# A change to a kernel

A Trainium2 kernel in Tile. Each change is traced through the code before it is run; then its result is given, and at the end why.

## The inputs

From the reference program:

~~~python
D_MODEL = 1024
BATCH = 1
SEQ = 256
DEPTH = 2
HEAD_DIM = 64
GDN_WIDTH = 3 * D_MODEL // 8
CONV_WIDTH = D_MODEL // 4
FOX_WIDTH = D_MODEL - GDN_WIDTH - CONV_WIDTH
MIX_WIDTH = GDN_WIDTH + CONV_WIDTH + FOX_WIDTH
GDN_HEADS = GDN_WIDTH // HEAD_DIM
FOX_HEADS = FOX_WIDTH // HEAD_DIM
GDN_SHORT_CONV = 4
GDN_CHUNK = 64
CONV_KERNEL = 31
FOX_BLOCK = 128
FFN_DENSE = ((8 * D_MODEL // 3 + 127) // 128) * 128
N_EXPERTS = 8
TOP_K = 2
FFN_EXPERT = 7 * D_MODEL // 2
MOE_BLOCK = 128
N_DENSE = (DEPTH + 1) // 2
N_MOE = DEPTH // 2
DEEPNORM_ALPHA = (2 * DEPTH) ** 0.25
DEEPNORM_BETA = (8 * DEPTH) ** -0.25
LN_EPS = 1e-5
NORM_EPS = 1e-6
IN_SIZES = (GDN_WIDTH, GDN_WIDTH, GDN_WIDTH, GDN_HEADS, GDN_HEADS, GDN_WIDTH,
            2 * CONV_WIDTH,
            FOX_WIDTH, FOX_WIDTH, FOX_WIDTH, FOX_HEADS)
IN_COLS = sum(IN_SIZES)
kernel_name = 'hybrid_gdn_conformer_fox_moe_deepnorm'
~~~

The reference program's inputs, by name, type and shape:

~~~text
x: float32 [1, 256, 1024]
w_in: float32 [2, 1024, 3218]
mix_scale: float32 [2, 1024]
w_out: float32 [2, 1024, 1024]
gdn_conv_w: float32 [2, 4, 1152]
gdn_a_log: float32 [2, 6]
gdn_dt_bias: float32 [2, 6]
gdn_norm_w: float32 [2, 64]
cnv_dw_w: float32 [2, 31, 256]
cnv_dw_b: float32 [2, 256]
cnv_ln_g: float32 [2, 256]
cnv_ln_b: float32 [2, 256]
fox_f_bias: float32 [2, 6]
ln_mix_g: float32 [2, 1024]
ln_mix_b: float32 [2, 1024]
ln_ffn_g: float32 [2, 1024]
ln_ffn_b: float32 [2, 1024]
ffn_w1: float32 [1, 1024, 2816]
ffn_w3: float32 [1, 1024, 2816]
ffn_w2: float32 [1, 2816, 1024]
moe_router: float32 [1, 1024, 8]
moe_w1: float32 [1, 8, 1024, 3584]
moe_w3: float32 [1, 8, 1024, 3584]
moe_w2: float32 [1, 8, 3584, 1024]
~~~

## The kernel

This version passes the check below. Parts that the changes do not touch are left out, as marked.

~~~python
from contextlib import ExitStack, nullcontext
import concourse.bass as bass
import concourse.tile as tile
from concourse import mybir
from concourse._compat import with_exitstack
F32 = mybir.dt.float32
F32R = mybir.dt.float32r
I32 = mybir.dt.int32
AF = mybir.ActivationFunctionType
OP = mybir.AluOpType
AX = mybir.AxisListType
PSUM = bass.MemoryType.PSUM
D = 1024
SEQ = 256
# ... lines 15 to 22 left out
FFN_EXPERT = 3584
NE = 8
# ... lines 25 to 31 left out
@with_exitstack
def tile_hybrid_decoder(ctx: ExitStack, tc: tile.TileContext, x_in, w_in, mix_scale, w_out, gdn_conv_w,
                        gdn_a_log, gdn_dt_bias, gdn_norm_w, cnv_dw_w, cnv_dw_b, cnv_ln_g, cnv_ln_b,
                        fox_f_bias, ln_mix_g, ln_mix_b, ln_ffn_g, ln_ffn_b, ffn_w1, ffn_w3, ffn_w2,
                        moe_router, moe_w1, moe_w3, moe_w2, out):
    nc = tc.nc
    V, S, G, T = nc.vector, nc.scalar, nc.gpsimd, nc.tensor
# ... lines 39 to 45 stand in the diff
        stack = ctx.enter_context(ExitStack())
        wp["more"] = stack.enter_context(tc.tile_pool(name=name, bufs=1, side="right", reuse_waits="tile"))
        wp["stack"] = stack
    def fewer_weights():
        wp["stack"].close()
        wp["more"] = None
    iot = mcst.tile([128, 128], F32, name="iot")
    G.iota(iot, pattern=[[1, 128]], base=0, channel_multiplier=-1, allow_small_or_imprecise_dtypes=True)
    ident = cst.tile([128, 128], F32, name="ident")
    V.tensor_scalar(ident, iot, 0.0, None, op0=OP.is_equal)
    upper = mcst.tile([128, 128], F32, name="upper")
    V.tensor_scalar(upper, iot, 0.0, None, op0=OP.is_ge)
    supper = cst.tile([128, 128], F32R, name="supper")
    V.tensor_scalar(supper, iot, 0.0, None, op0=OP.is_gt)
# ... lines 60 to 77 left out
    V.tensor_scalar(up64, jp, 0.0, None, op0=OP.is_ge)
    V.tensor_scalar(id64, jp, 0.0, None, op0=OP.is_equal)
    V.tensor_scalar(msk_dt, up64, 2.0 * BIG, -BIG, op0=OP.mult, op1=OP.add)
    ci = tmp.tile([128, 64], I32, name="ci")
    ri = tmp.tile([128, 64], I32, name="ri")
    G.iota(ci, pattern=[[1, 64]], base=0, channel_multiplier=0)
    G.iota(ri, pattern=[[0, 64]], base=0, channel_multiplier=1)
    V.tensor_scalar(ri, ri, 63, None, op0=OP.bitwise_and)
    V.tensor_tensor(ri, ri, ci, op=OP.bitwise_xor)
# ... lines 87 to 89 left out
    V.tensor_scalar(xlo_, jp, 0.0, None, op0=OP.is_lt)
    V.tensor_mul(xlo_, xlo_, xr)
    lvl = []
    for k in range(6):
# ... lines 94 to 96 left out
        lvl.append(m)
    lvl0t = mcst.tile([128, 64], F32, name="lvl0t")
    V.tensor_scalar(lvl0t, jp, 0.0, None, op0=OP.is_gt)
    V.tensor_mul(lvl0t, lvl0t, xr)
    V.tensor_scalar(lvl0t, lvl0t, 1.0, None, op0=OP.is_equal)
    tmp_stack.close()
# ... lines 103 to 108 left out
    xt = cst.tile([128, NB, D], F32, name="xt")
    for b in range(NB):
        nc.sync.dma_start(xt[:, b, :], x_in[0, b * 128:(b + 1) * 128, :])
    par, small = [], []
    for l in range(2):
        pt = mcst.tile([128, 128], F32, name=f"par{l}")
        sm = mcst.tile([128, 18], F32, name=f"small{l}")
        par.append(pt)
        small.append(sm)
    rt = cst.tile([128, 8, NE], F32, name="rt")
    def load_params(l, q_small):
        q = nc.gpsimd
        rows = mcst.tile([R_ROWS, 128], F32, name="rows", tag="rows", bufs=1)
        for i, t in enumerate((gdn_a_log, gdn_dt_bias, fox_f_bias)):
            q_small.dma_start(small[l][:, 6 * i:6 * i + 6],
                              bass.AP(tensor=t.tensor, offset=t.offset + l * H, ap=[[0, 128], [1, H]]))
        q.dma_start(rows[R_C4:R_C31], gdn_conv_w[l].rearrange("k (i c) -> (k i) c", c=128))
        q.dma_start(rows[R_C31:R_CB], cnv_dw_w[l].rearrange("k (i c) -> (k i) c", c=128))
        q.dma_start(rows[R_CB:R_LG], cnv_dw_b[l].rearrange("(i c) -> i c", c=128))
        q.dma_start(rows[R_LG:R_LB], cnv_ln_g[l].rearrange("(i c) -> i c", c=128))
        q.dma_start(rows[R_LB:R_MS], cnv_ln_b[l].rearrange("(i c) -> i c", c=128))
        q.dma_start(rows[R_MS:R_NW], mix_scale[l].rearrange("(i c) -> i c", c=128))
        for s in range(2):
            q.dma_start(rows[R_NW:R_ROWS, 64 * s:64 * s + 64], gdn_norm_w[l].rearrange("(o c) -> o c", o=1))
        return rows
    def turn_params(l, rows, p):
        T.transpose(p[:, :R_ROWS], rows, ident[:R_ROWS, :R_ROWS])
# ... lines 136 to 140 left out
    def bcast_row(dst, src_row):
        nc.gpsimd.dma_start(dst, bass.AP(tensor=src_row.tensor, offset=src_row.offset, ap=[[0, 128], [1, D]]))
    rows_ = [load_params(0, nc.sync), None]
    def split(src, hi, lo):
        S.activation(hi, src, AF.Copy)
        return V.tensor_sub(lo, src, hi.bitcast(F32))
    def stage(src, a, b, which=None, into=None):
        if which is None:
            which = ("base", "more")[wp["n"] % 2] if wp["more"] else "base"
            wp["n"] += 1
        t = into
        if t is None:
            t = wp[which].tile([128, 2048], F32, name="w", tag="w", bufs=WB[0])
        t = t[:, :a * b].rearrange("p (a b) -> p a b", a=a)
# ... lines 155 to 160 stand in the diff
        for name, n in (("whi", WB[1]), ("wlo", WB[2])):
            if wp["small"] and m <= 1024:
                t = wp["small"].tile([128, 1024], F32R, name=name, tag=name, bufs=1)
            else:
                t = wp[which].tile([128, 2048], F32R, name=name, tag=name, bufs=n)
            r.append(t[:, :m].rearrange("p (a b) -> p a b", a=w.shape[1]))
        d = 2 if w.shape[1] == 2 else 1
        h = w.shape[d] // 2
# ... lines 169 to 174 stand in the diff
    def mm3(o, terms, first, last, wide):
        n = len(terms)
        for i, (a, b) in enumerate(terms):
            T.matmul(o, a[0], b[0], start=first and i == 0, stop=False)
            if wide:
                T.matmul(o, a[1], b[0], start=False, stop=False)
            else:
                T.matmul(o, a[0], b[1], start=False, stop=False)
        for i, (a, b) in enumerate(terms):
            if wide:
                m = T.matmul(o, a[0], b[1], start=False, stop=last and i == n - 1)
            else:
                m = T.matmul(o, a[1], b[0], start=False, stop=last and i == n - 1)
        return m
    def rsqrt_small(dst, src, n, eps, scale, pool):
        m = V.tensor_scalar(dst, src, scale, eps, op0=OP.mult, op1=OP.add)
        G.tensor_tensor(dst, dst, mhalf[:, :n], op=OP.pow)
# ... lines 192 to 195 left out
    xhl = [cst.tile([128, 8, SEQ], F32R, name=n) for n in ("xth", "xtl")]
    def transpose_x(b, mk):
        for g in range(2):
            p = mk()
            for j in range(4):
                k = 4 * g + j
                T.transpose(p[:, j * 128:(j + 1) * 128], xt[:, b, k * 128:(k + 1) * 128], ident)
            pv = p.rearrange("p (j t) -> p j t", j=4)
            hi = xhl[0][:, 4 * g:4 * g + 4, b * 128:(b + 1) * 128]
            lo = xhl[1][:, 4 * g:4 * g + 4, b * 128:(b + 1) * 128]
            S.activation(hi, pv, AF.Copy)
            marks["x"] = V.tensor_sub(lo, pv, hi.bitcast(F32))
    def layer_norm_block(b, y, gam, bet, lp):
        xb = xt[:, b, :]
        r = lp.tile([128, D], F32, name="lnr", tag="lnr", bufs=2) if y else xb
        for h, yy in enumerate(y or ()):
            V.scalar_tensor_tensor(r[:, 512 * h:512 * h + 512], xb[:, 512 * h:512 * h + 512], ALPHA, yy,
                                   op0=OP.mult, op1=OP.add)
# ... lines 214 to 220 left out
        for h in range(2):
            c = slice(512 * h, 512 * h + 512)
            V.scalar_tensor_tensor(r[:, c], r[:, c], mv[:, 0:1], gam[:, c], op0=OP.subtract, op1=OP.mult)
            last = V.scalar_tensor_tensor(xb[:, c], r[:, c], rs, bet[:, c], op0=OP.mult, op1=OP.add)
        return last
    def mixer(l):
        W = w_in[l].rearrange("(j p) c -> p j c", p=128)
        P = par[l]
        if wp["more"]:
            fewer_weights()
        with ExitStack() as es:
# ... lines 232 to 235 left out
            wp["small"] = gp
            def columns(c0, n):
                return load(W[:, :, c0:c0 + n], 8, n)
# ... lines 239 to 248 left out
            def put_mixed(i, t, src, f):
                hi, lo = mix[0][:, i, t], mix[1][:, i, t]
# ... lines 251 to 381 left out
            def normed(cvs, name, factor, mul=None):
# ... lines 383 to 385 left out
                for i in range(3):
                    hs = slice(2 * i, 2 * i + 2)
# ... lines 388 to 396 left out
                for i in range(3):
                    hs = slice(2 * i, 2 * i + 2)
# ... lines 399 to 421 left out
            def in_chunk(b, left, name):
                p = g1(), g1()
                for h in range(H):
                    hp, i = h % 2, h // 2
                    hs = slice(64 * hp, 64 * hp + 64)
# ... lines 427 to 564 left out
            def fox_heads(tiles):
                for i in tiles:
# ... lines 567 to 572 left out
                    for hp in range(2):
                        h = 2 * i + hp
                        hs = slice(64 * hp, 64 * hp + 64)
                        nb = gp.tile([128, 384], F32, name="nb", tag="nb", bufs=3)
# ... lines 577 to 593 left out
                        pt = f1()
# ... lines 595 to 609 left out
            def recurrence():
# ... lines 611 to 631 left out
                for b in range(NB):
# ... lines 633 to 635 left out
                    for c in range(2):
# ... lines 637 to 640 left out
                        else:
                            pve, pvo = g1(), g1()
                            for h in range(H):
                                hp, i = h % 2, h // 2
                                hs = slice(64 * hp, 64 * hp + 64)
# ... lines 646 to 651 left out
                            for h in range(H):
                                hp, i = h % 2, h // 2
                                hs = slice(64 * hp, 64 * hp + 64)
# ... lines 655 to 724 left out
            done = None
            def out_proj(k, b):
# ... lines 727 to 729 left out
                hi, lo = wo[k]
                for hf in range(2):
                    cc = slice(512 * hf, 512 * hf + 512)
# ... lines 733 to 743 left out
            with after("norm"):
# ... lines 745 to 749 left out
                if l == 1:
                    with after("xT"):
                        for b in range(NB):
                            split(xt[:, b, :], xh[:, b, :], xl[:, b, :])
    xh, xl = [t.rearrange("p a b -> p (a b)").rearrange("p (b d) -> p b d", b=NB) for t in xhl]
    logits = cst.tile([128, NB, NE], F32, name="logits")
    def route(b, mk, lp):
        xT = lp.tile([128, 8, 128], F32, name="xT", tag="xT", bufs=2)
        for g in range(2):
            p = mk()
            for j in range(4):
                k = 4 * g + j
                T.transpose(p[:, 128 * j:128 * j + 128], xt[:, b, 128 * k:128 * k + 128], ident)
            pv = p.rearrange("p (j t) -> p j t", j=4)
            marks["xT"] = S.activation(xT[:, 4 * g:4 * g + 4, :], pv, AF.Copy)
        p = mk()
        for j in range(8):
            T.matmul(p[:, :NE], xT[:, j, :], rt[:, j, :], start=(j == 0), stop=(j == 7))
        V.tensor_copy(logits[:, b, :], p[:, :NE])
    def dense_ffn(l):
# ... lines 770 to 773 left out
        with ExitStack() as es:
            gp = es.enter_context(tc.tile_pool(name="ffn", bufs=1, reuse_waits="tile"))
            ps = es.enter_context(tc.tile_pool(name="fps", bufs=1, space=PSUM, reuse_waits="tile"))
            gam = gp.tile([128, D], F32, name="gam")
            bta = gp.tile([128, D], F32, name="bta")
            bcast_row(gam, ln_ffn_g[l])
            bcast_row(bta, ln_ffn_b[l])
            py = [[ps.tile([128, 512], F32, name="py", tag="py", bufs=4) for hf in range(2)] for b in range(NB)]
            nf = FFN_DENSE // 128
            def down(w2, hs, g, bs=range(NB)):
                for b in bs:
                    t = slice(b * 128, b * 128 + 128)
                    for hf in range(2):
                        cc = slice(512 * hf, 512 * hf + 512)
                        mm3(py[b][hf], [((hh[:, t], hl[:, t]), (w2[0][:, a, cc], w2[1][:, a, cc]))
                                        for a, (hh, hl) in enumerate(hs)], g == 0, g == nf // 2 - 1, True)
            pend = None
            for g in range(nf // 2):
                with after("x") if g == 1 else nullcontext():
                    w1, w3 = [load(w[:, :, 256 * g:256 * g + 256], 8, 256, None if g else "more") for w in (W1, W3)]
                hs = []
                for a in range(2):
                    ph = ps.tile([128, 2, SEQ], F32, name="ph", tag="ph", bufs=4)
                    for m, w in ((0, w1), (1, w3)):
                        mm3(ph[:, m, :], [((w[0][:, j, a * 128:a * 128 + 128], w[1][:, j, a * 128:a * 128 + 128]),
                                           (xhl[0][:, j, :], xhl[1][:, j, :])) for j in range(8)], True, True, False)
                    h = gp.tile([128, SEQ], F32, name="h", tag="h", bufs=3)
                    S.activation(h, ph[:, 0, :], AF.Silu)
                    V.tensor_mul(h, h, ph[:, 1, :])
                    hh = gp.tile([128, SEQ], F32R, name="hh", tag="hh", bufs=5)
                    hl = gp.tile([128, SEQ], F32R, name="hl", tag="hl", bufs=5)
                    split(h, hh, hl)
                    hs.append((hh, hl))
                if pend and g < nf // 2 - 1:
                    down(*pend)
                    pend = None
                with after("x") if g == 0 else nullcontext():
                    w2 = load(W2[:, 2 * g:2 * g + 2, :], 2, D)
                last, pend = pend, (w2, hs, g)
            n = None
            for b in range(NB):
                for pd in (last, pend):
                    down(*pd, [b])
                with tc.issue_after(n.ins) if n else nullcontext():
                    n = layer_norm_block(b, py[b], gam, bta, gp)
            marks["norm"] = n
            with after("norm"):
                for b in range(NB):
# ... lines 822 to 827 stand in the diff
            def t1():
                return ps.tile([128, 512], F32, name="t1", tag="t1", bufs=2)
            experts = {0: 0}
            order_i = gp.tile([128, 2 * NE + 1], I32, name="order_i")
            class Job:
                def __init__(self, k, n, base=0):
                    self.k, self.n, self.base = k, n, base
                    self.x = None
                def rows(self, w):
                    if self.k not in experts:
                        experts[self.k] = nc.values_load(
                            order_i[0:1, self.k:self.k + 1], engines=[mybir.EngineType.SP], min_val=0, max_val=NE - 1,
                            skip_runtime_bounds_check_because="a rank of 8 experts")
                    e = experts[self.k]
                    w = w[li, e:e + 1] if isinstance(e, int) else w[li, bass.ds(e, 1)]
                    return w.rearrange("o (j p) f -> p (o j) f", p=128)
                def ys(self):
                    return [ps.tile([128, 512], F32, name="py", tag="py", bufs=6) for hf in range(2)]
            NF = FFN_EXPERT // 512
            def first_pieces(jb, w, f):
                w = jb.rows(w)
                return [(w[:, j:j + 4, 512 * f:512 * f + 512], 4, 512) for j in (0, 4)]
# ... lines 850 to 856 stand in the diff
            spare = [spare[0][:, :2048], spare[0][:, 2048:], gp.tile([128, 2048], F32, name="spare", tag="xg", bufs=2)]
            early = [stage(*s, which=("more", "base")[i // 2]) for i, s in enumerate(piece_list[:4])]
            early[:2] = [parts(s) for s in early[:2]]
            early += [stage(*s) for s in piece_list[4:10]]
            early += [stage(*s, into=t) for s, t in zip(piece_list[10:], spare)]
            def fetch(*src):
                nonlocal early
                if not early:
                    return load(*src)
                w = early.pop(0)
                return w if isinstance(w, list) else parts(w)
            sel = gp.tile([128, NB, NE], F32R, name="sel")
            gate = gp.tile([128, NB, NE], F32, name="gate")
            later = gp.tile([128, NE, NE], F32, name="later")
            G.iota(later, pattern=[[1, NE], [-1, NE]], base=0, channel_multiplier=0,
                   allow_small_or_imprecise_dtypes=True)
# ... lines 873 to 880 stand in the diff
                other = v[:, :, None, :].to_broadcast(sh)
                own = v[:, :, :, None].to_broadcast(sh)
                gt = gp.tile(sh, F32, name="gt", tag="gt", bufs=1)
                eq = gp.tile(sh, F32, name="eq", tag="eq", bufs=1)
                V.tensor_tensor(gt, other, own, op=OP.is_gt)
                V.tensor_tensor(eq, other, own, op=OP.is_equal)
                V.tensor_mul(eq, eq, later[:, None].to_broadcast(sh))
                V.tensor_add(gt, gt, eq)
                V.tensor_reduce(dst, gt, axis=AX.X, op=OP.add)
            rank = gp.tile([128, NB, NE], F32, name="rank")
            ranks(rank, logits, NB)
            V.tensor_scalar(sel, rank, 2.0, None, op0=OP.is_lt)
            p = t1()
            own = sel.rearrange("p b e -> p (b e)")
            T.matmul(p[:, 0:2 * NE], supper, own, start=True, stop=False)
            T.matmul(p[:, NE:2 * NE], ones_r, sel[:, 0, :], start=False, stop=True)
            T.matmul(p[:, 2 * NE:4 * NE], ones_r, own, start=True, stop=True)
            pos = gp.tile([128, NB, NE], F32, name="pos")
            V.scalar_tensor_tensor(pos, p[:, :2 * NE].rearrange("p (b e) -> p b e", b=NB), 1.0, sel.bitcast(F32),
                                   op0=OP.add, op1=OP.mult)
# ... lines 901 to 909 stand in the diff
            def chore(n=1):
                while chores and n:
                    n -= 1
                    if next(chores[0][1], "end") == "end":
                        chores.pop(0)
            def finish(jb):
                while any(jb is c[0] for c in chores):
                    chore()
            def bank(tag):
# ... lines 919 to 935 stand in the diff
                        for b in range(NB):
                            for src in (xh, xl):
                                T.matmul(p[:w], oh[:, b, :w], src[:, b, 512 * hf:512 * hf + 512],
                                         start=(b == 0 and src is xh), stop=(b == NB - 1 and src is xl))
                        S.activation(xs[hf][:w], p[:w], AF.Copy)
                        yield
                    for hf in range(2):
# ... lines 943 to 949 stand in the diff
                    pt = bank(tag)
                    for b in range(NB):
                        T.transpose(pt[:, 128 * b:128 * b + 128], oh[:, b, :].bitcast(F32), ident)
                    ohT = gp.tile([128, NB, 128], F32R, name="ohT", tag="ohT", bufs=5)
                    V.tensor_copy(ohT, pt[:, :256].rearrange("p (b t) -> p b t", b=NB))
                    jb.ohT.append(ohT)
                    yield
            def scatter(jb, tag):
                def halves(hf):
                    r = []
                    for y in jb.y:
                        t = gp.tile([128, 2, 512], F32R, name="yT", tag="hT", bufs=4)
                        split(y[hf], t[:, 0], t[:, 1])
                        r.append(t)
                    return r
                def spread(b, hf, ys):
                    cc = slice(512 * hf, 512 * hf + 512)
                    p = bank(tag)
                    for i, (ohT, y) in enumerate(zip(jb.ohT, ys)):
                        T.matmul(p, ohT[:, b, :], y[:, 0], start=(i == 0), stop=False)
                        T.matmul(p, ohT[:, b, :], y[:, 1], start=False, stop=(i == len(ys) - 1))
                    V.scalar_tensor_tensor(xt[:, b, cc], p, gatej[:, b, jb.k:jb.k + 1], xt[:, b, cc],
                                           op0=OP.mult, op1=OP.add)
                if len(jb.y) == 1:
                    ys = [halves(0), halves(1)]
                    yield
                    for b in range(NB):
                        for hf in range(2):
                            spread(b, hf, ys[hf])
                            yield
                else:
                    for hf in range(2):
                        ys = halves(hf)
                        yield
                        for b in range(NB):
                            spread(b, hf, ys)
                            yield
            def flat(a):
                return a.rearrange("p s t -> p (s t)")
            def mm_packed(o, terms, first, last):
                n = len(terms)
                for i, (a, b) in enumerate(terms[:-1]):
                    T.matmul(o, flat(a), b[0], start=first and i == 0, stop=False)
                for a, b in terms:
                    T.matmul(o[:64], a[:, 0, :], b[1], start=False, stop=False)
                a, b = terms[-1]
                T.matmul(o, flat(a), b[0], start=first and n == 1, stop=last)
            def first(jb, w, f):
                p = bank("t1")
                for j, src in zip((0, 4), first_pieces(jb, w, f)):
                    hi, lo = fetch(*src)
                    mm3(p, [((jb.x[:, j + q, 0, :], jb.x[:, j + q, 1, :]), (hi[:, q, :], lo[:, q, :]))
                            for q in range(4)], j == 0, j == 4, True)
                return p
            def second(jb, hT, f):
                if f == 0:
                    jb.y = [jb.ys()]
                for q, src in zip((0, 2), second_pieces(jb, f)):
                    hi, lo = fetch(*src)
                    for hf in range(2):
                        cc = slice(512 * hf, 512 * hf + 512)
                        mm3(jb.y[0][hf], [((hT[:, 0, q + k, :], hT[:, 1, q + k, :]), (hi[:, k, cc], lo[:, k, cc]))
                                          for k in range(2)], f == 0 and q == 0, f == NF - 1 and q == 2, True)
            def one_by_one(jobs, then=()):
                pend = None
                for jb, nxt in zip(jobs, [[j] for j in jobs[1:]] + [list(then)]):
                    if jb.x is None:
                        chores.append((jb, gather(jb, "py")))
                    for f in range(NF):
                        if f == 0:
                            finish(jb)
                        p1 = first(jb, moe_w1, f)
                        chore()
                        p3 = first(jb, moe_w3, f)
                        h = gp.tile([128, 512], F32, name="h", tag="h", bufs=2)
                        S.activation(h, p1, AF.Silu)
                        V.tensor_mul(h, h, p3)
                        chore()
                        if pend:
                            second(*pend)
                            if f == 0:
                                chores.append((pend[0], scatter(pend[0], "py")))
                                chore()
                        pt = bank("t1")
                        for q in range(4):
                            T.transpose(pt[:, 128 * q:128 * q + 128], h[:, 128 * q:128 * q + 128], ident)
                        hT = gp.tile([128, 1024], F32R, name="hT", tag="hT", bufs=4)
                        hT = hT.rearrange("p (s q t) -> p s q t", q=4, s=2)
                        split(pt.rearrange("p (q t) -> p q t", q=4), hT[:, 0], hT[:, 1])
                        pend = (jb, hT, f)
                        if f == NF - 4:
# ... lines 1041 to 1130 stand in the diff
            with tc.issue_after(marks["gathered"].ins):
                early[2:4] = [parts(s) for s in early[2:4]]
            mx = gp.tile([128, NB, 2], F32, name="mx")
            V.tensor_reduce(mx[:, :, 0:1], logits, axis=AX.X, op=OP.max)
            V.tensor_sub(gate, logits, mx[:, :, 0:1].to_broadcast([128, NB, NE]))
            S.activation(gate, gate, AF.Exp)
            V.tensor_mul(gate, gate, sel.bitcast(F32))
            V.tensor_reduce(mx[:, :, 1:2], gate, axis=AX.X, op=OP.add)
            V.reciprocal(mx[:, :, 1:2], mx[:, :, 1:2])
            V.tensor_mul(gate, gate, mx[:, :, 1:2].to_broadcast([128, NB, NE]))
            with after("xT"):
                for b in range(NB):
                    S.activation(xt[:, b, :], xt[:, b, :], AF.Copy, scale=ALPHA)
            key = gp.tile([128, 1, NE], F32, name="key")
            V.tensor_copy(key[:, 0, :], cnt)
            V.memset(key[:, :, 0:1], 1.0e6)
            erank = gp.tile([128, 1, NE], F32, name="erank")
            ranks(erank, key, 1)
            job = gp.tile(sq, F32, name="job")
            V.tensor_tensor(job, erank.to_broadcast(sq), e_idx[:, :, None].to_broadcast(sq),
                            op=OP.is_equal)
            by = gp.tile(sq, F32, name="by")
            def by_job(dst, v):
                V.tensor_mul(by, job, v[:, None, :].to_broadcast(sq))
                V.tensor_reduce(dst, by, axis=AX.X, op=OP.add)
            order = gp.tile([128, 2 * NE + 1], F32, name="order")
            by_job(order[:, 0:NE], e_idx)
            for b in range(NB):
# ... lines 1159 to 1170 stand in the diff
            gam, bta = norm[:, :D], norm[:, D:2 * D]
# ... lines 1172 to 1178 stand in the diff
            n = None
            for b in range(NB):
                with tc.issue_after(n.ins) if n else nullcontext():
                    n = layer_norm_block(b, None, gam, bta, gp)
                for h in range(2):
                    c = slice(512 * h, 512 * h + 512)
                    nc.sync.dma_start(out[0, b * 128:(b + 1) * 128, c], xt[:, b, c])
# ... lines 1186 to 1190 left out
    mixers.close()
    moe(1)
_INS = ['x', 'w_in', 'mix_scale', 'w_out', 'gdn_conv_w', 'gdn_a_log', 'gdn_dt_bias', 'gdn_norm_w', 'cnv_dw_w',
        'cnv_dw_b', 'cnv_ln_g', 'cnv_ln_b', 'fox_f_bias', 'ln_mix_g', 'ln_mix_b', 'ln_ffn_g', 'ln_ffn_b',
        'ffn_w1', 'ffn_w3', 'ffn_w2', 'moe_router', 'moe_w1', 'moe_w3', 'moe_w2']
_OUTS = [((1, 256, 1024), 'float32')]
def kernel(**inputs):
# ... lines 1198 to 1200 left out
    from concourse import mybir as _mybir
    from concourse.bass_utils import run_bass_kernel_spmd as _run
    nc = _bacc.Bacc("TRN2", target_bir_lowering=False, num_devices=1)
    arrays, args = {}, []
    for name in _INS:
        a = _np.ascontiguousarray(inputs[name])
        arrays[f"in_{name}_dram"] = a
        args.append(nc.dram_tensor(f"in_{name}_dram", a.shape, _mybir.dt.from_np(a.dtype), kind="ExternalInput").ap())
    for i, (shape, dtype) in enumerate(_OUTS):
        dt = _mybir.dt.from_np(_np.dtype(dtype))
        args.append(nc.dram_tensor(f"out_{i}_dram", shape, dt, kind="ExternalOutput").ap())
# ... lines 1212 to 1215 left out
~~~

## The check

Each version is built for the chip and then run in the instruction-level simulator with its race detector on. The run must end, and the outputs must be finite and agree with the reference within bounds. A version can fail by a data race, a semaphore race, a deadlock, NaN or inf, wrong values, a read of memory that it has not written, or a refusal by the build. The simulator fills memory that was never written with NaN and refuses most reads of bytes that still belong to an earlier tile. Tile gives a tile its slot at its first write; tiles of one tag take their slots in the order in which the code first writes them, while other ready work may be reordered; a deadlock over slots is found when the kernel is built.

## Change 1, to the kernel above

~~~diff
--- before.py
+++ after.py
@@ -39,7 +39,7 @@
     cst = ctx.enter_context(tc.tile_pool(name="cst", bufs=1))
     mixers = ctx.enter_context(ExitStack())
     mcst = mixers.enter_context(tc.tile_pool(name="mcst", bufs=1, reuse_waits="tile"))
-    wp = {"more": None, "small": None, "n": 0,
+    wp = {"more": None, "small": None, "n": 0, "whole": False,
           "base": ctx.enter_context(tc.tile_pool(name="wgt", bufs=1, side="right", reuse_waits="tile"))}
     WB = (3, 2, 2)
     def more_weights(name):
@@ -155,6 +155,8 @@
         nc.sync.dma_start(t, src)
         return which, t
     def parts(staged):
+        if wp["whole"]:
+            return whole_parts(staged)
         which, w = staged
         r = []
         m = w.shape[1] * w.shape[2]
@@ -169,6 +171,15 @@
         for c in (slice(0, h), slice(h, 2 * h)):
             c = (slice(None),) * d + (c,)
             split(w[c], *[t[c] for t in r])
+        return r
+    def whole_parts(staged):
+        which, w = staged
+        m = w.shape[1] * w.shape[2]
+        r = []
+        for name, n in (("whi", WB[1]), ("wlo", WB[2])):
+            t = wp[which].tile([128, 2048], F32R, name=name, tag=name, bufs=n)
+            r.append(t[:, :m].rearrange("p (a b) -> p a b", a=w.shape[1]))
+        split(w, *r)
         return r
     def load(*args):
         return parts(stage(*args))
@@ -822,6 +833,7 @@
                     transpose_x(b, lambda: ps.tile([128, 512], F32, name="pxT", tag="ph", bufs=4))
     def moe(l):
         li = l // 2
+        wp["whole"] = True
         with ExitStack() as es:
             gp = es.enter_context(tc.tile_pool(name="moe", bufs=1, reuse_waits="tile"))
             ps = es.enter_context(tc.tile_pool(name="eps", bufs=1, space=PSUM, reuse_waits="tile"))
@@ -850,7 +862,7 @@
             def second_pieces(jb, f):
                 W2 = jb.rows(moe_w2)
                 return [(W2[:, 4 * f + q:4 * f + q + 2, :], 2, D) for q in (0, 2)]
-            main = [Job(0, 128), Job(1, 256)] + [Job(k, 128 if k < 5 else 64) for k in range(2, NE)]
+            main = [Job(0, 128), Job(1, 192), Job(2, 128)] + [Job(k, 64) for k in range(3, NE)]
             piece_list = [s for f in range(3) for w in (moe_w1, moe_w3) for s in first_pieces(main[0], w, f)]
             piece_list[8:8] = second_pieces(main[0], 0)
             spare = [gp.tile([128, 4096], F32, name="spare", tag="xb", bufs=1)]
@@ -873,8 +885,8 @@
             V.tensor_scalar(later, later, 0.0, None, op0=OP.is_gt)
             e_idx = gp.tile([128, NE], F32, name="e_idx")
             G.iota(e_idx, pattern=[[1, NE]], base=0, channel_multiplier=0, allow_small_or_imprecise_dtypes=True)
-            slots = gp.tile([128, SEQ], F32, name="slots")
-            G.iota(slots, pattern=[[1, SEQ]], base=1, channel_multiplier=0, allow_small_or_imprecise_dtypes=True)
+            slots = gp.tile([128, SEQ + 64], F32, name="slots")
+            G.iota(slots, pattern=[[1, SEQ + 64]], base=1, channel_multiplier=0, allow_small_or_imprecise_dtypes=True)
             sq = [128, NE, NE]
             def ranks(dst, v, n):
                 sh = [128, n, NE, NE]
@@ -901,9 +913,6 @@
             cnt = gp.tile([128, NE], F32, name="cnt")
             V.tensor_copy(cnt, p[:, 2 * NE:3 * NE])
             V.tensor_add(cnt, cnt, p[:, 3 * NE:4 * NE])
-            pair = gp.tile([128, 2, 64], F32, name="pair")
-            V.tensor_copy(pair, slots[:, None, :64].to_broadcast([128, 2, 64]))
-            pair = pair.rearrange("p s t -> p (s t)")
             posj = gp.tile([128, NB, NE], F32, name="posj")
             gatej = gp.tile([128, NB, NE], F32, name="gatej")
             chores = []
@@ -919,17 +928,19 @@
                 return ps.tile([128, 512], F32, name=tag, tag=tag, bufs={"t1": 2, "py": 6}[tag])
             def gather(jb, tag, pos=posj):
                 n, k = jb.n, jb.k
-                big = n == 256
-                w = min(n, 128)
+                big = n > 128
                 x = gp.tile([128, 4096 if big else 2048], F32R, name="x", tag="xb" if big else "xg",
                             bufs=1 if big else 2)
                 jb.x = x = x[:, :16 * n].rearrange("p (j s t) -> p j s t", j=8, s=2)
                 jb.ohT = []
-                for c in range(n // w):
+                for c in range(0, n, 128):
+                    w = min(n - c, 128)
                     oh = gp.tile([128, NB, 128], F32R, name="oh", tag="oh", bufs=2)
-                    row = pair if n == 64 else slots[:, jb.base + 128 * c:jb.base + 128 * c + 128]
                     for b in range(NB):
-                        V.tensor_scalar(oh[:, b, :], row, pos[:, b, k:k + 1], None, op0=OP.is_equal)
+                        dst, row = oh[:, b, :], slots[:, jb.base + c:jb.base + c + w]
+                        if w == 64:
+                            dst, row = dst.rearrange("p (s t) -> p s t", s=2), row[:, None, :].to_broadcast([128, 2, 64])
+                        V.tensor_scalar(dst, row, pos[:, b, k:k + 1], None, op0=OP.is_equal)
                     xs = [gp.tile([128, 512], F32, name="xs", tag="h", bufs=2) for hf in range(2)]
                     for hf in range(2):
                         p = bank(tag)
@@ -943,7 +954,7 @@
                         p = bank(tag)
                         for j in range(4):
                             T.transpose(p[:, w * j:w * j + w], xs[hf][:w, 128 * j:128 * j + 128], ident[:w, :w])
-                        cut = x[:, 4 * hf:4 * hf + 4, :, w * c:w * c + w]
+                        cut = x[:, 4 * hf:4 * hf + 4, :, c:c + w]
                         marks["gathered"] = split(p[:, :4 * w].rearrange("p (j t) -> p j t", j=4),
                                                   cut[:, :, 0], cut[:, :, 1])
                         yield
@@ -1041,90 +1052,109 @@
                             chores.extend((j, gather(j, "py")) for j in nxt)
                         chore()
                 return pend
-            def side_by_side(big, small, pend):
-                n = FFN_EXPERT // 256
-                steps = [(jb, f) for jb in small for f in range(n)]
-                late = big_late = None
+            def packed(jobs, tag):
+                pend = None
+                def close(jb, h, f):
+                    pt = bank("t1")[:, :256].rearrange("p (q t) -> p q t", q=4)
+                    for q in range(4):
+                        T.transpose(pt[:, q, :], h[:, 128 * q:128 * q + 128], ident[:64, :64])
+                    sT = gp.tile([128, 4, 2, 64], F32R, name="sT", tag="hT", bufs=4)
+                    split(pt, sT[:, :, 0, :], sT[:, :, 1, :])
+                    if f == 0:
+                        jb.y = [jb.ys()]
+                    for q, src in zip((0, 2), second_pieces(jb, f)):
+                        hi, lo = load(*src)
+                        for hf in range(2):
+                            cc = slice(512 * hf, 512 * hf + 512)
+                            mm_packed(jb.y[0][hf], [(sT[:, q + k], (hi[:, k, cc], lo[:, k, cc])) for k in range(2)],
+                                      f == 0 and q == 0, f == NF - 1 and q == 2)
+                        yield
+                    if f == NF - 1:
+                        chores.append((jb, scatter(jb, tag)))
+                        chore()
+                for n, jb in enumerate(jobs):
+                    if jb.x is None:
+                        chores.append((jb, gather(jb, tag)))
+                    for f in range(NF):
+                        if f == 0:
+                            finish(jb)
+                        both = [gp.tile([64, 512], F32, name="both", tag="both", bufs=3) for m in range(2)]
+                        for m, w in enumerate((moe_w1, moe_w3)):
+                            p = bank("t1")
+                            for j, src in zip((0, 4), first_pieces(jb, w, f)):
+                                hi, lo = load(*src)
+                                mm_packed(p, [(jb.x[:, j + q], (hi[:, q, :], lo[:, q, :])) for q in range(4)],
+                                          j == 0, j == 4)
+                                yield
+                            S.activation(both[m], p[64:], AF.Copy)
+                            V.tensor_add(both[m], both[m], p[:64])
+                            if m == 0:
+                                S.activation(both[0], both[0], AF.Silu)
+                            chore()
+                        V.tensor_mul(both[0], both[0], both[1])
+                        if pend:
+                            yield from close(*pend)
+                        pend = (jb, both[0], f)
+                        if f == NF - 3 and n + 1 < len(jobs):
+                            chores.append((jobs[n + 1], gather(jobs[n + 1], tag)))
+                        chore()
+                yield from close(*pend)
+            def wide(big):
+                n, nt = FFN_EXPERT // 256, big.n
+                before = None
                 for f in range(n + 1):
-                    now = steps[3 * f:3 * f + 3]
                     if f < n:
-                        hT = gp.tile([128, 2, 2, SEQ], F32R, name="jT", tag="hT", bufs=4)
+                        hT = gp.tile([128, 2, 2 * nt], F32R, name="jT", tag="hT", bufs=4)
                         ws = [load(big.rows(w)[:, :, 256 * f:256 * f + 256], 8, 256) for w in (moe_w1, moe_w3)]
                         if f == 0:
                             finish(big)
                         for a in range(2):
-                            p = bank("t1").rearrange("p (m t) -> p m t", m=2)
+                            p = bank("t1")[:, :2 * nt].rearrange("p (m t) -> p m t", m=2)
                             for m, w in enumerate(ws):
                                 mm3(p[:, m, :], [((w[0][:, j, a * 128:a * 128 + 128], w[1][:, j, a * 128:a * 128 + 128]),
                                                   (big.x[:, j, 0, :], big.x[:, j, 1, :])) for j in range(8)],
                                     True, True, False)
-                            h = gp.tile([128, SEQ], F32, name="h", tag="h", bufs=2)
+                            h = gp.tile([128, nt], F32, name="h", tag="h", bufs=2)
                             S.activation(h, p[:, 0, :], AF.Silu)
                             V.tensor_mul(h, h, p[:, 1, :])
-                            split(h, hT[:, a, 0, :], hT[:, a, 1, :])
-                    if f == 0:
+                            hi = hT[:, a, :nt]
+                            S.activation(hi, h, AF.Copy)
+                            for t, o in ((slice(0, 128), 256), (slice(128, nt), 192)):
+                                V.tensor_sub(hT[:, a, o:o + t.stop - t.start], h[:, t], hi[:, t].bitcast(F32))
+                            yield
+                    if f > 0:
+                        if f == 1:
+                            big.y = [big.ys() for g in range(2)]
+                        hi, lo = load(big.rows(moe_w2)[:, 2 * f - 2:2 * f, :], 2, D)
+                        for hf in range(2):
+                            cc = slice(512 * hf, 512 * hf + 512)
+                            ws = [(hi[:, k, cc], lo[:, k, cc]) for k in range(2)]
+                            mm3(big.y[0][hf], [((before[:, k, :128], before[:, k, 256:]), ws[k]) for k in range(2)],
+                                f == 1, f == n, True)
+                            mm_packed(big.y[1][hf], [(before[:, k, 128:256].rearrange("p (s t) -> p s t", s=2), ws[k])
+                                                     for k in range(2)], f == 1, f == n)
+                        if f == n:
+                            chores.append((big, scatter(big, "t1")))
+                            chore()
+                        yield
+                    if f < n:
+                        before = hT
+            def side_by_side(big, small, pend):
+                a, b = wide(big), packed(small, "t1")
+                na, nb = 3 * (FFN_EXPERT // 256), 6 * NF * len(small)
+                done = 0
+                for i in range(na):
+                    next(a)
+                    if i == 0:
                         second(*pend)
                         chores.append((pend[0], scatter(pend[0], "py")))
                         chore()
-                    else:
-                        if f == 1:
-                            big.y = [big.ys() for g in range(2)]
-                        hi, lo = load(big.rows(moe_w2)[:, 2 * f - 2:2 * f, :], 2, D)
-                        for g, y in enumerate(big.y):
-                            t = slice(128 * g, 128 * g + 128)
-                            for hf in range(2):
-                                cc = slice(512 * hf, 512 * hf + 512)
-                                mm3(y[hf], [((big_late[:, k, 0, t], big_late[:, k, 1, t]), (hi[:, k, cc], lo[:, k, cc]))
-                                            for k in range(2)], f == 1, f == n, True)
-                        if f == n:
-                            chores.append((big, scatter(big, "t1")))
-                            chore()
-                    if f < n:
-                        big_late = hT
-                    if late:
-                        hs, before = late
-                        pt = bank("t1")[:, :384].rearrange("p (q t) -> p q t", q=6)
-                        for q in range(6):
-                            T.transpose(pt[:, q, :], hs[:, q // 2, 0, 128 * (q % 2):128 * (q % 2) + 128],
-                                        ident[:64, :64])
-                        sT = gp.tile([128, 6, 2, 64], F32R, name="hT", tag="hT", bufs=4)
-                        split(pt, sT[:, :, 0, :], sT[:, :, 1, :])
-                    if now:
-                        both = gp.tile([64, 3, 2, 256], F32, name="both", tag="both", bufs=1)
-                    for i in range(3):
-                        if now:
-                            jb, fs = now[i]
-                            if jb.x is None:
-                                chores.append((jb, gather(jb, "t1")))
-                            ws = [load(jb.rows(w)[:, :, 256 * fs:256 * fs + 256], 8, 256) for w in (moe_w1, moe_w3)]
-                            finish(jb)
-                            p = bank("t1").rearrange("p (m t) -> p m t", m=2)
-                            for m, w in enumerate(ws):
-                                mm_packed(p[:, m, :], [(jb.x[:, j], (w[0][:, j, :], w[1][:, j, :])) for j in range(8)],
-                                          True, True)
-                            S.activation(both[:, i], p[64:], AF.Copy)
-                            V.tensor_add(both[:, i], both[:, i], p[:64])
-                        chore()
-                        if late:
-                            jb, fs = before[i]
-                            if fs == 0:
-                                jb.y = [jb.ys()]
-                            hi, lo = load(jb.rows(moe_w2)[:, 2 * fs:2 * fs + 2, :], 2, D)
-                            for hf in range(2):
-                                cc = slice(512 * hf, 512 * hf + 512)
-                                mm_packed(jb.y[0][hf], [(sT[:, 2 * i + k], (hi[:, k, cc], lo[:, k, cc]))
-                                                        for k in range(2)],
-                                          fs == 0, fs == n - 1)
-                            if fs == n - 1:
-                                chores.append((jb, scatter(jb, "t1")))
-                                chore()
-                    if now:
-                        S.activation(both[:, :, 0, :], both[:, :, 0, :], AF.Silu)
-                        V.tensor_mul(both[:, :, 0, :], both[:, :, 0, :], both[:, :, 1, :])
-                        late = (both, now)
-                        for jb, _ in steps[3 * f + 3:3 * f + 9]:
-                            if jb.x is None and not any(jb is c[0] for c in chores):
-                                chores.append((jb, gather(jb, "t1")))
+                    while done * na < (i + 1) * nb and next(b, "end") != "end":
+                        done += 1
+                for _ in a:
+                    pass
+                for _ in b:
+                    pass
                 chore(100)
             for _ in gather(main[0], "t1", pos):
                 pass
@@ -1159,12 +1189,14 @@
                 by_job(posj[:, b, :], pos[:, b, :])
                 by_job(gatej[:, b, :], gate[:, b, :])
             by_job(order[:, NE:2 * NE], cnt)
-            V.tensor_scalar(order[:, 2 * NE:], order[:, NE + 5:NE + 6], 64.0, None, op0=OP.add)
+            V.tensor_scalar(order[:, 2 * NE:], order[:, NE + 3:NE + 4], 64.0, None, op0=OP.add)
+            V.scalar_tensor_tensor(order[:, 2 * NE:], order[:, NE + 1:NE + 2], -64.0, order[:, 2 * NE:],
+                                   op0=OP.add, op1=OP.max)
             for k in (0, 2):
                 V.tensor_tensor(order[:, 2 * NE:], order[:, 2 * NE:], order[:, NE + k:NE + k + 1], op=OP.max)
             V.tensor_copy(order_i, order)
-            pend = one_by_one([main[k] for k in (0, 2, 3, 4)], [main[1], main[5]])
-            side_by_side(main[1], main[5:], pend)
+            pend = one_by_one([main[k] for k in (0, 2)], [main[1], main[3]])
+            side_by_side(main[1], main[3:], pend)
             over = nc.values_load(order_i[0:1, 2 * NE:2 * NE + 1], min_val=0, max_val=SEQ,
                                   skip_runtime_bounds_check_because="a count of 256 tokens")
             norm = gp.tile([128, 4096], F32, name="norm", tag="xb", bufs=1)
@@ -1172,7 +1204,7 @@
             bcast_row(gam, ln_ffn_g[l])
             bcast_row(bta, ln_ffn_b[l])
             with tc.If(over > 128):
-                pend = one_by_one([Job(k, 128, 128) for k in (0, 2, 3)] + [Job(k, 128, 64) for k in (5, 6, 7)])
+                pend = one_by_one([Job(k, 128, 192 if k == 1 else 128 if k < 3 else 64) for k in range(NE)])
                 second(*pend)
                 chores.append((pend[0], scatter(pend[0], "t1")))
                 chore(100)
~~~

### Trace

1. The hunks in order.
 - `wp` gains `"whole": False`.
 - `parts` branches to `whole_parts`, which takes `whi`/`wlo` tiles of [128, 2048] F32R from `wp[which]` and does one `split` instead of two half splits.
 - `moe` sets `wp["whole"] = True`.
 - `main` sizes become 128, 192, 128, then five of 64 (previously 128, 256, 128, 128, 128, 64, 64, 64).
 - `slots` grows to 320 columns; `pair` goes.
 - `gather` steps `c` by 128 tokens with a width `w` per chunk.
 - `side_by_side` becomes two generators, `packed` and `wide`, over PSUM tags `t1` (2) and `py` (6) and SBUF tags `hT` (4), `h` (2) and `both` (3).
 - The overflow count, the job lists and the overflow jobs change.

2. `whole_parts`: is anything read before it is written, or a slot size wrong? `split(w, *r)` writes all of `hi` on ACT, then `lo` on Vector from `hi.bitcast(F32)`. Tags, sizes and bufs equal those in `parts`. The flag is set at the start of `moe(1)`, the final call. `which` is carried through `into=` stages as before. Closed.

3. Sizes against the overflow test. `ranks` makes job 0 expert 0 (key 1.0e6) and orders the rest downwards by count. The test column is max(cnt3+64, cnt1-64, cnt0, cnt2) > 128, so it fires for cnt3>64, cnt1>192, cnt0>128 or cnt2>128, which matches the sizes 64/192/128/128. Jobs 4 to 7 have counts at most cnt3. Overflow bases are 192 for k=1 (slots 193..320), 128 for k=0 and 2 (129..256), and 64 for the others (65..192). Of 512 assignments, jobs 1, 2 and 3 have cnt3 at most 170, inside 192. The widest slice is `slots[:, 192:320]`, exactly the new width. The value is at most 256, within `max_val=SEQ`. The in-place `scalar_tensor_tensor` uses one [128,1] column on both sides. Closed.

4. `gather` at n=192. `x[:, :3072]` gives j=8, s=2, t=192. Trip c=0: w=128, `row = slots[:, 0:128]`. Trip c=128: w=64, `slots[:, 128:192]` broadcast to [128,2,64] into both halves of `oh`, so all 128 columns are written before `T.transpose(... oh[:, b, :] ...)`. `xs[hf][:64]` is written and read with `ident[:64, :64]`; `cut = x[..., 128:192]` fills the rest. Every byte of x that `wide` reads is written. At n=64 the only c is 0, the same form as the old `pair`.

5. `wide` layout. `hT` is [128, 2, 384]: hi in 0:192, lo of tokens 0:128 at 256:384, lo of 128:192 at 192:256. Group 0 reads `[:, k, :128]` and `[:, k, 256:]`. Group 1 reads 128:256 as s=2, t=64: hi of 128:192, then their lo. Correct pairing. `mm_packed` puts hi·b0+hi·b1 in rows 0:64 and lo·b0 in 64:128; the duplicated `ohT` rows sum them in `spread`. The `p` tile holds 384 fp32 in one bank. The m=1 start clears bits but keeps m=0's finished data, as the Trainium skill's PSUM page says of `first_mm`.

6. `packed` accumulation. `mm_packed(p, ..., j == 0, j == 4)`: the first matmul at j=0 covers 128 rows × 512 columns with start; all others lack it. No other group enters that bank across the yield, since the tile stays live. `second_pieces` rows 4f+q+k meet `sT[:, q + k]`. Start is set only at f=0, q=0, and stop at f=6, q=2. `both[m]` is written by ACT from `p[64:]`, then Vector adds `p[:64]`: one PSUM input. `both` is 3×2048 = 6144 B, the old total too.

7. Trip counts. `wide` yields 2 + 13·3 + 1 = 42 = `na`. `packed` yields 35·4 + 35·2 = 210 = `nb`. Each wide step is followed by 5 packed steps. The closing `for _ in a` and `for _ in b` run both tails, so the last scatter is appended; `chore(100)` drains it.

8. Is job 3 gathered twice? Job 2 reaches f=3 and queues gather(1) and gather(3); 10 chore calls follow, which is gather(1)'s ten yields. `finish(big)` pops it. Gather(3) is then unstarted and `main[3].x` is None. But at i=0 `chore()` runs before the first `next(b)`; the head is gather(3), whose first step sets `jb.x`. `if jb.x is None` is false. Closed. Later jobs: the gather is queued at f=4, and 7 chore calls precede the next job against 6 needed.

9. `py` slots. Big holds 4 from i=4, a packed job holds 2: full. Does scatter(2,"py") still want banks then? Its halves and two spreads run at packed f=0; spreads 3 and 4 run at f=1 before `close` writes job 3's y. Closed: in `side_by_side` no gather or scatter asks for `py` after the six are taken, as the later ones use `t1`. Job 3's y is read by `halves` in the closing chore, before job 4's y starts.

10. `t1` slots. `packed` keeps one p over yields; `wide` opens and finishes one per step; a chore opens one at a time after packed's p is read. At most 2 are live. Big's last chore uses at most one beside packed's.

11. `hT` slots. `wide` keeps at most two (`before`, current). The scatter keeps two yT. `sT` would be a fifth. For job 3's scatter: halves at the close, spreads (0,0), (0,1), (1,0) before the next `close`, so yT0 is finished when sT is written: jT, jT, yT1, sT = 4. Closed. `ohT` reaches 4 of 5, `xg` 2 of 2.

12. Weight slots. `wide` keeps w1 and w3 over the a=0 yield while packed loads five pieces. Consecutive stages alternate pools, so each pool keeps one of its two `whi` slots free; each piece is used before the next in that pool. Slots come from the free pool, so no held slot has to be waited for.

13. `h` slots: xs0 and xs1 are both live between gather steps 2 and 3. Does a wide step fall inside? Block F covers yields 6F-1..6F+4 and the window covers the points after yields 6F+1 and 6F+2. F=5, 12 and 26 give 31/32, 73/74 and 157/158; F=19 gives 115, a multiple of 5. So at i=23 (f=8, a=0) `h` is a third tile in a tag of 2. Its slot needs the step 3 transposes, whose `t1` bank must come from packed's p, as wide's p waits on `h`. Packed's p needs one more piece (a `whi` slot is free), its matmuls, and `both` (3 of 3); none depends on `h`. The transposes then free xs0 and `h` proceeds. This needs ready work to pass the blocked ACT instruction, which the scheduler may do; `one_by_one` likewise writes `h` with both xs live, there with the gather on `py`. No cycle found.

14. Overflow branch: eight 128-wide jobs, experts 1..7 already loaded by the main pass, `norm` in `xb` and no big gather. `early` is used up by job 0 before that. Closed.

15. Weighing up: values, shapes and coverage hold, and no unordered access appears. The riskiest new access is wide's `h` at i=23, closed by packed's `V.tensor_add(both[m], both[m], p[:64])`, which frees the bank for the transposes. The remaining risk is a slot deadlock at build. The forecast is a pass.

Verdict before the run: it passes the check (chance of passing: 82 in 100).

### Result

The version passed the check. It also gave the right result on a Trainium2 chip.

## Why change 1 passed

A near version was refused by the build:

~~~text
AssertionError: matmul: the stationary operand (lhsT) lowers to [[768, 128], [192, 2], [1, 64]], which must be a [K, M] pattern with exactly one free dimension (got 3 dims including the partition dim); slice or rearrange lhsT so its free dims merge (the compiler back end: "RHS AP can only have one free dimension")
  line 1195, in moe: side_by_side(main[1], main[3:], pend)
  line 1143, in side_by_side: next(a)
  line 1131, in wide: mm_packed(big.y[1][hf], [(before[:, k, :, 128:], ws[k]) for k in range(2)], f == 1, f == n)
  line 1003, in mm_packed: T.matmul(o, flat(a), b[0], start=first and i == 0, stop=False)
~~~

From that version to this one (the hunks that bear on the fault; 2 others are left out):

~~~diff
--- before.py
+++ after.py
@@ -997,5 +997,5 @@
                             yield
             def flat(a):
-                return a
+                return a.rearrange("p s t -> p (s t)")
             def mm_packed(o, terms, first, last):
                 n = len(terms)
@@ -1105,5 +1105,5 @@
                 for f in range(n + 1):
                     if f < n:
-                        hT = gp.tile([128, 2, 2, nt], F32R, name="jT", tag="hT", bufs=4)
+                        hT = gp.tile([128, 2, 2 * nt], F32R, name="jT", tag="hT", bufs=4)
                         ws = [load(big.rows(w)[:, :, 256 * f:256 * f + 256], 8, 256) for w in (moe_w1, moe_w3)]
                         if f == 0:
@@ -1118,5 +1118,8 @@
                             S.activation(h, p[:, 0, :], AF.Silu)
                             V.tensor_mul(h, h, p[:, 1, :])
-                            split(h, hT[:, a, 0, :], hT[:, a, 1, :])
+                            hi = hT[:, a, :nt]
+                            S.activation(hi, h, AF.Copy)
+                            for t, o in ((slice(0, 128), 256), (slice(128, nt), 192)):
+                                V.tensor_sub(hT[:, a, o:o + t.stop - t.start], h[:, t], hi[:, t].bitcast(F32))
                             yield
                     if f > 0:
@@ -1127,7 +1130,8 @@
                             cc = slice(512 * hf, 512 * hf + 512)
                             ws = [(hi[:, k, cc], lo[:, k, cc]) for k in range(2)]
-                            mm3(big.y[0][hf], [((before[:, k, 0, :128], before[:, k, 1, :128]), ws[k]) for k in range(2)],
+                            mm3(big.y[0][hf], [((before[:, k, :128], before[:, k, 256:]), ws[k]) for k in range(2)],
                                 f == 1, f == n, True)
-                            mm_packed(big.y[1][hf], [(before[:, k, :, 128:], ws[k]) for k in range(2)], f == 1, f == n)
+                            mm_packed(big.y[1][hf], [(before[:, k, 128:256].rearrange("p (s t) -> p s t", s=2), ws[k])
+                                                     for k in range(2)], f == 1, f == n)
                         if f == n:
                             chores.append((big, scatter(big, "t1")))
~~~

The tightest place is the 64-token tail of the 192-token job, used as a packed stationary operand. The build message supplies the rule: `lhsT` must have exactly one free dimension. It is not drawn from a skill page.

The near version stored `jT` as `[128, 2, 2, nt]` and passed `before[:, k, :, 128:]`. With `nt` = 192 the hi and lo tails start 192 elements apart and each is 64 long. They cannot merge, and the message prints exactly this: `[[768, 128], [192, 2], [1, 64]]`, where 768 = 2·2·192.

The passing version makes `jT` `[128, 2, 2 * nt]`. Hi fills 0:192, the pairs `(slice(0, 128), 256), (slice(128, nt), 192)` put the lo tail at 192:256 and the lo of the first 128 tokens at 256:384. `before[:, k, 128:256]` is then one run of 128: hi tail, then lo tail. `flat`, `a.rearrange("p s t -> p (s t)")`, merges it. The other packed operands, `jb.x[:, j + q]` at n = 64 and `sT[:, q + k]`, already have s step 64.

Group 0 reads `[:, k, :128]` and `[:, k, 256:]`, so pairing and values hold. Widths also hold: `slots` has 320 columns, and the overflow slice for job 1 is 192:320.

The trace in hindsight. The forecast was right. Step 5 decided it: it works out the `[128, 2, 384]` layout and the pairing. It closes on values alone, though, and never asks whether the stationary operand has a single free dimension, the constraint that the layout exists to meet. The recounts agree: 42 and 210 yields, 5 packed steps per wide step, 6144 B for `both`, window at 115.

Step 12 rests on the `more` pool being open, whose call is left out. Step 13 rests on the scheduler letting ready work pass a blocked `h` write. The pass settles that no slot deadlock is found at build, the doubt left in step 15.

To carry over. When a packed hi/lo matmul operand is sliced out of a tile whose token count no longer equals the slice width, write out the stationary operand's steps and counts and check that its free dimensions merge into one.
